# A change to a kernel

A Trainium2 kernel in raw Bass. Each change is traced through the code before it is run; then its result is given, and at the end why.

## The inputs

From the reference program:

~~~python
D_MODEL = 1024
BATCH = 1
SEQ = 512
DEPTH = 2
H_ATTN = 8
D_ATTN = 64
ATTN_QK = H_ATTN * 2 * D_ATTN
ATTN_V = H_ATTN * 2 * D_ATTN
Q_BLOCK = 128
N_BUCKETS = 32
MAX_DISTANCE = 128
H_MLSTM = 4
DK_MLSTM = 128
DV_MLSTM = 256
MLSTM_QK = H_MLSTM * DK_MLSTM
MLSTM_V = H_MLSTM * DV_MLSTM
N_MLSTM_GATES = 4
CONV_WIDTH = 3
MLSTM_CHUNK = 64
D_FF = ((8 * D_MODEL // 3 + 255) // 256) * 256
EPS = 1e-6
SPLIT_SIZES = (ATTN_QK, ATTN_QK, ATTN_V, MLSTM_QK, MLSTM_QK, MLSTM_V, MLSTM_V,
               N_MLSTM_GATES * H_MLSTM, D_MODEL, D_MODEL)
D_IN = 2 * ATTN_QK + ATTN_V + 2 * MLSTM_QK + 2 * MLSTM_V + N_MLSTM_GATES * H_MLSTM + 2 * D_MODEL
kernel_name = 'hybrid_diffattn_mlstm_encoder'
_drawn_inputs = setup_inputs
def setup_inputs(seed: int = 0) -> dict:
    key = jax.random.key(seed)
    ks = jax.random.split(key, 24)
    nrm = jax.random.normal
    D = D_MODEL
    def gain(k, n):
        return 1.0 + 0.05 * nrm(k, (DEPTH, n), jnp.float32)
    ib = 0.1 * nrm(ks[13], (DEPTH, 2, H_MLSTM), jnp.float32)
    fb = jnp.linspace(3.0, 6.0, H_MLSTM, dtype=jnp.float32) + 0.1 * nrm(ks[14], (DEPTH, 2, H_MLSTM), jnp.float32)
    return {
        'x': nrm(ks[0], (BATCH, SEQ, D), jnp.float32),
        'rel_bias': 0.5 * nrm(ks[1], (N_BUCKETS, H_ATTN), jnp.float32),
        'ln_mix_pre': gain(ks[2], D),
        'ln_mix_post': gain(ks[3], D),
        'ln_ffn_pre': gain(ks[4], D),
        'ln_ffn_post': gain(ks[5], D),
        'w_in': nrm(ks[6], (DEPTH, D, D_IN), jnp.float32) * D ** -0.5,
        'lambda_q1': 0.1 * nrm(ks[7], (DEPTH, D_ATTN), jnp.float32),
        'lambda_k1': 0.1 * nrm(ks[8], (DEPTH, D_ATTN), jnp.float32),
        'lambda_q2': 0.1 * nrm(ks[9], (DEPTH, D_ATTN), jnp.float32),
        'lambda_k2': 0.1 * nrm(ks[10], (DEPTH, D_ATTN), jnp.float32),
        'attn_subln': gain(ks[11], 2 * D_ATTN),
        'mlstm_conv': nrm(ks[12], (DEPTH, CONV_WIDTH, 2 * MLSTM_QK), jnp.float32) * CONV_WIDTH ** -0.5,
        'mlstm_gate_bias': jnp.concatenate([ib, fb], axis=1),
        'mlstm_norm': gain(ks[15], MLSTM_V),
        'w_branch_attn': nrm(ks[16], (DEPTH, ATTN_V, D), jnp.float32) * ATTN_V ** -0.5,
        'w_branch_mlstm': nrm(ks[17], (DEPTH, MLSTM_V, D), jnp.float32) * MLSTM_V ** -0.5,
        'w_out': nrm(ks[18], (DEPTH, D, D), jnp.float32) * D ** -0.5,
        'w_gate_up': nrm(ks[19], (DEPTH, D, 2 * D_FF), jnp.float32) * D ** -0.5,
        'w_down': nrm(ks[20], (DEPTH, D_FF, D), jnp.float32) * D_FF ** -0.5,
    }
def setup_inputs(seed=0):
    import zlib
    import numpy as np
    out = dict(_drawn_inputs(seed))
    spreads = {}
    factors = {'lambda_q2': 3.392}
    for name, (base, spread) in spreads.items():
        noise = np.random.default_rng([zlib.crc32(name.encode()), seed]).standard_normal(out[name].shape)
        drawn = base * np.exp(spread * noise) if base else spread * noise
        out[name] = __import__('jax').numpy.asarray(drawn.astype(out[name].dtype))
    for name, factor in factors.items():
        out[name] = (out[name] * factor).astype(out[name].dtype)
    return out
~~~

## The kernel

This version passes the check below. Parts that the changes do not touch are left out, as marked.

~~~python
import math
from contextlib import ExitStack, contextmanager
import concourse.bass as bass
from concourse import mybir
F32 = mybir.dt.float32
F32R = mybir.dt.float32r
ALU = mybir.AluOpType
ACT = mybir.ActivationFunctionType
P = 128
D = 1024
T = 512
KC = D // P
TB = T // P
HA = 8
DA = 64
HM = 4
DK = 128
DV = 256
DFF = 2816
FC = DFF // P
# ... lines 21 to 24 left out
U_GATE = 0
U_ATT = U_GATE + 2
U_MLSTM = U_ATT + 3 * HA
U_MERGE = U_MLSTM + 6 * HM
U_OUT = U_MERGE + 4 * KC
U_FFN = U_OUT + KC
U_DOWN = U_FFN + 2 * FC
UNITS = U_DOWN + 3 * KC
RAW_SLOTS = 4
SPLIT_SLOTS = 2
# ... lines 35 to 42 left out
TOEP_SIZE = (P + 1) * 2 * T
class Count:
    def __init__(self):
        self.base, self.k = 0, 0
    def next(self, n=1):
        self.k += n
        return self.base + self.k
    def now(self):
        return self.base + self.k
# ... lines 52 to 62 left out
def hybrid_encoder(nc, depth, x_in, stream, small_in, rel_in, onehot_in, rows_dram, toep_dram, out):
    ctx = ExitStack()
    with ctx:
        sem = lambda name: ctx.enter_context(nc.semaphore(name))
        free = [nc.sbuf_base + (-nc.sbuf_base) % 64]
        def place(name, shape, dt, at=None):
            n = 4
            for s in shape[1:]:
                n *= s
            n += -n % 64
            off = free[0] if at is None else at
            if at is None:
                free[0] += n
            return nc.alloc_sbuf_tensor_at(name, shape, dt, offset=off), off + n
        def new(name, shape, dt=F32):
            return place(name, shape, dt)[0]
        ident = new("ident", [P, P])
        ones = new("ones", [P, T])
# ... lines 81 to 83 left out
        mask_fw = new("mask_fw", [P, P])
        mask_bw = new("mask_bw", [P, P])
        small_all = new("small_all", [P, depth, SMALL])
        small = new("small", [P, SMALL])
        lam = new("lam", [P, 8])
        raw = [new(f"raw{i}", [P, D]) for i in range(RAW_SLOTS)]
        w_hi = [new(f"w_hi{i}", [P, D], F32R) for i in range(SPLIT_SLOTS)]
        w_lo = [new(f"w_lo{i}", [P, D], F32R) for i in range(SPLIT_SLOTS)]
        x = new("x", [P, KC, T])
        h_at = free[0]
        h_hi = new("h_hi", [P, KC, T], F32R)
        h_lo = new("h_lo", [P, KC, T], F32R)
        y, _ = place("y", [P, KC, T], F32, h_at)
# ... lines 97 to 102 stand in the diff
        m_at = free[0]
        m_hi = new("m_hi", [P, KC, T], F32R)
        m_lo = new("m_lo", [P, KC, T], F32R)
# ... lines 106 to 109 left out
        s_tile = [new(f"s{i}", [P, T]) for i in range(8)]
        q_t = [new(f"q_t{i}", [P, T]) for i in range(2)]
# ... lines 112 to 118 stand in the diff
        for i in range(2):
            t_, at = place(f"v_tok{i}", [P, TB, P], F32, at)
            v_tok.append(t_)
# ... lines 122 to 127 stand in the diff
        at = work_at
        gates = []
# ... lines 130 to 133 left out
        at = work_at
# ... lines 135 to 138 left out
        masked, masked_at = [], at
# ... lines 140 to 142 left out
        qm, at = place("qm", [P, T], F32, at)
        km, at = place("km", [P, T], F32, at)
# ... lines 145 to 148 left out
        vm, at = place("vm", [P, TB, DV + 1], F32, at)
# ... lines 150 to 153 left out
        hm, at = place("hm", [P, TB, DV], F32, at)
        hp, at = place("hp", [P, 8], F32, at)
        hg, at = place("hg", [P, 2, 2, TB], F32, at)
        sel, at = place("sel", [P, 2, P], F32, at)
        dn, at = place("dn", [P, 4, TB], F32, at)
        assert at <= nc.sbuf_usable_end, at
        free[0] = max(free[0], at)
        at = work_at
        g_hi, at = place("g_hi", [P, KC, T], F32R, at)
        g_lo, at = place("g_lo", [P, KC, T], F32R, at)
# ... lines 164 to 169 left out
        f_hi, at = place("f_hi", [P, FC, T], F32R, mix_at)
        f_lo, at = place("f_lo", [P, FC, T], F32R, at)
        sil = []
        for i in range(2):
            t_, at = place(f"sil{i}", [P, T], F32, at)
            sil.append(t_)
        pf, at = place("pf", [P, T], F32, at)
# ... lines 177 to 183 stand in the diff
        oa = ctx.enter_context(nc.psum_tensor("oa", [P, T], F32))
        mi = ctx.enter_context(nc.psum_tensor("mi", [P, T], F32))
        s_raw = [sem(f"raw_full{i}") for i in range(RAW_SLOTS)]
        s_hi = sem("w_hi_done")
        s_split = sem("w_split_done")
        s_unit = [sem(f"unit_done{i}") for i in range(2)]
        s_pj_free = [sem(f"pj_free{i}") for i in range(2)]
        s_sc_free = [sem(f"sc_free{i}") for i in range(2)]
        s_tp_free = [sem(f"tp_free{i}") for i in range(2)]
        s_oa_free = sem("oa_free")
        s_mi_free = sem("mi_free")
# ... lines 195 to 200 stand in the diff
        s_sq = sem("square_ready")
        s_squsd = sem("square_summed")
# ... lines 203 to 205 left out
        s_h = sem("h_chunk_ready")
        s_act = sem("act_chain")
        s_dve = sem("dve_chain")
# ... lines 209 to 220 left out
        s_vtr = sem("v_transposed")
        s_vtok = sem("v_tokens_ready")
        s_sc = sem("scores_done")
        s_max = sem("row_max_ready")
        s_exp = sem("exp_ready")
        s_a = sem("a_ready")
        s_atr = sem("a_transposed")
        s_at = sem("a_t_ready")
        s_pv = sem("pv_done")
        s_sqa = sem("head_square_ready")
        s_ssa = sem("head_square_summed")
        s_ra = sem("head_rinv_ready")
        s_ao = sem("head_output_ready")
        s_hpar = sem("mlstm_head_params_ready")
        s_bc = sem("stabiliser_broadcast")
        s_mask = sem("masked_ready")
        s_dexp = sem("decay_ready")
        s_cv = sem("conv_ready")
        s_qm = sem("silu_ready")
# ... lines 240 to 251 left out
        s_sg = sem("merge_sigmoid_ready")
        s_mg = sem("merged_ready")
# ... lines 254 to 259 stand in the diff
        block = ctx.enter_context(nc.Block())
        @block.sync
# ... lines 262 to 267 stand in the diff
                    sp.dma_start(raw[s][:], stream[bass.ds(i * RAW_SLOTS + s, 1), :, :].rearrange("a p n -> (a p) n")).then_inc(s_raw[s], 16)
        @block.gpsimd
        def _(pool):
            pool.memset(ident[:], 0.0).then_inc(s_pool, 1)
            pool.memset(mask_fw[:], 0.0).then_inc(s_pool, 1)
            pool.memset(mask_bw[:], 0.0).then_inc(s_pool, 1)
            pool.memset(ones[:], 1.0).then_inc(s_const, 1)
# ... lines 275 to 301 left out
        def _(pe):
            pj_use = [Count(), Count()]
            sc_use = [Count(), Count()]
            tp_use = [Count(), Count()]
            oa_use, mi_use = Count(), Count()
# ... lines 307 to 313 stand in the diff
            pe.wait_ge(s_in, 64)
            for i in range(2):
# ... lines 316 to 351 stand in the diff
            def taken(bank):
# ... lines 353 to 382 stand in the diff
                         oa_use: 2, mi_use: 2, hparn: 1, qmn: 1, vmtokn: 2, amn: 1, hnn: 1}
            per_layer = {pj_use[0]: 71, pj_use[1]: 71,
# ... lines 385 to 391 stand in the diff
                pe.wait_ge(s_lam_in, lamn.next())
# ... lines 393 to 401 stand in the diff
                    pe.wait_ge(s_ready, cnt.next())
# ... lines 403 to 429 stand in the diff
                        taken(e)
                        for j in range(TB):
                            mm = pe.transpose(tp[e][:, j * P:(j + 1) * P], vm_t[e][:, j * P:(j + 1) * P], ident[:])
                        mm.then_inc(s_vmtr, 1)
                    pe.wait_ge(s_qm, qmn.next())
                    for jb in range(TB):
                        pe.wait_ge(s_sc_free[jb % 2], sc_use[jb % 2].next())
# ... lines 437 to 453 left out
                    for e in range(2):
                        pe.wait_ge(s_sc_free[e], sc_use[e].next())
                        for tb in range(TB):
                            mm = pe.transpose(sc[e][:, tb * P:(tb + 1) * P], hm[:, tb, e * P:(e + 1) * P], ident[:])
                        mm.then_inc(s_htr, 1)
                mon.next(2 * HM)
                with loop(pe, KC, {pj_use[0]: 2, pj_use[1]: 2}) as i:
                    tile(l, U_MERGE, h_hi, h_lo, i * 4)
                    tile(l, U_MERGE + 1, h_hi, h_lo, i * 4)
                    pe.wait_ge(s_mo, mon.now())
                    tile(l, U_MERGE + 2, a_hi, a_lo, i * 4)
                    tile(l, U_MERGE + 3, m_hi, m_lo, i * 4)
# ... lines 466 to 478 stand in the diff
                pe.wait_ge(s_ff, ffn.next(FC))
                for j in range(KC):
                    pe.wait_ge(s_pj_free[j % 2], pj_use[j % 2].next())
# ... lines 482 to 490 stand in the diff
            def link(ins):
# ... lines 492 to 497 stand in the diff
            act.dma_start(relt[:], rel_in).then_inc(s_in, 16)
            act.dma_start(small_all[:], small_in.rearrange("l p c -> p l c")).then_inc(s_in, 16)
            act.wait_ge(s_const, 7)
            for i in range(2):
# ... lines 502 to 513 stand in the diff
                act.activation(sq[k % 2][:], src, ACT.Square).then_inc(s_sq, 1)
            def rinv_from_mi(width, ready):
                link(act.activation(rinv[:], mi[:], ACT.Ln, scale=1.0 / width, bias=eps[:]))
                act.sem_inc(s_mi_free, 1)
                act.activation(rinv[:], rinv[:], ACT.Exp, scale=-0.5).then_inc(ready, 1)
            def norm_before():
                for k in range(KC):
                    act.wait_ge(s_x, xn.next())
                    square(x[:, k, :], k)
                act.wait_ge(s_squsd, squsd.next(KC))
                rinv_from_mi(D, s_rinv)
                for k in range(KC):
                    act.wait_ge(s_hf, hfn.next())
                    act.activation(h_hi[:, k, :], hf[k % 3][:], ACT.Copy).then_inc(s_hhi, 1)
# ... lines 528 to 535 stand in the diff
                ins = act.activation(dst, pj[u % 2][:], func, scale=scale, bias=bias_ap)
                if done is None:
                    ins.then_inc(s_pj_free[u % 2], 1)
                else:
                    link(ins)
                    act.sem_inc(s_pj_free[u % 2], 1)
                    act.sem_inc(done, 1)
            def load_bias(h, passed, b):
                act.dma_start(bias[b][:], toep_dram[bass.ds(passed + h, 1), P - 1:P - 1 + P * 2 * T].rearrange(
                    "a (p n) -> (a p) n", p=P)[:, 0:TOEP]).then_inc(s_bias[b], 16)
            tpi = [0]
            def from_tp(dst, done, cnt, s_full):
# ... lines 548 to 552 left out
                act.sem_inc(done, 1)
            def qkv(l, h, extra):
                p = h % 2
                u = U_ATT + 3 * h
                evac(l, u, extra, q_t[p][:], scale=DA ** -0.5)
                evac(l, u + 1, extra, k_t[p][:])
                evac(l, u + 2, extra, v_t[:])
            def v_tokens(p):
# ... lines 561 to 567 stand in the diff
                act.wait_ge(s_lam_sum, lamn.next())
                link(act.activation(lam[:, 2:4], mi[:, 0:2], ACT.Exp))
                act.sem_inc(s_mi_free, 1)
                act.sem_inc(s_lam_exp, 1)
# ... lines 572 to 574 left out
                link(act.activation(g_abs[:], g_f[:], ACT.Abs))
                link(act.activation(g_abs[:], g_abs[:], ACT.Exp, scale=-1.0))
# ... lines 577 to 613 stand in the diff
                        act.wait_ge(s_mask, maskn.next())
                        for jb in range(TB):
# ... lines 616 to 619 left out
                            if rest.stop > rest.start:
                                act.activation(tile_[:, rest], tp[d][:, rest], ACT.Exp, bias=b)
                            last = act.activation(tile_[:, me], masked[d][:, jb, :], ACT.Exp, bias=b)
# ... lines 623 to 632 stand in the diff
                        act.wait_ge(s_vmtr, vmtrn.next())
                        link(act.activation(vm[:, :, e * P:(e + 1) * P],
                                            tp[e][:].rearrange("p (b n) -> p b n", b=TB), ACT.Copy))
                        act.sem_inc(s_tp_free[e], 1)
                        act.sem_inc(s_vmtok, 1)
                    evac(l, U_MLSTM + 4, h * 3, sig_o[0][:], func=ACT.Sigmoid)
                    for tb in range(TB):
                        act.wait_ge(s_hm, hmn.next())
                        last = act.activation(sq[tb // 2][:, tb % 2 * DV:(tb % 2 + 1) * DV], hm[:, tb, :], ACT.Square, accum_out=dn[:, 2, tb:tb + 1])
# ... lines 642 to 658 left out
            act.wait_ge(s_x, xn.next(KC))
# ... lines 660 to 662 left out
        def _(dve):
            chain = Count()
            def link(ins):
# ... lines 666 to 672 stand in the diff
                return t_[:, bass.ds(i, 1), :].rearrange("p a t -> p (a t)")
            def norm_before(g):
                dve.wait_ge(s_rinv, rinvn.next())
                def low(k):
                    dve.wait_ge(s_hhi, hhin.next())
                    dve.tensor_tensor(h_lo[:, k, :], hf[k % 3][:], h_hi[:, k, :].bitcast(F32),
                                      ALU.subtract).then_inc(s_h, 1)
                for k in range(KC):
                    if k >= 3:
                        dve.wait_ge(s_h, hn.next())
                    dve.scalar_tensor_tensor(out=hf[k % 3][:], in0=x[:, k, :], scalar=small[:, g + k:g + k + 1],
                                             in1=rinv[:], op0=ALU.mult, op1=ALU.mult).then_inc(s_hf, 1)
# ... lines 685 to 688 left out
            def norm_after(l, last_units, g):
                for j, u in enumerate(last_units):
                    dve.wait_ge(s_unit[u % 2], unit(l, u))
# ... lines 692 to 707 stand in the diff
            with loop(dve, depth, per_layer) as l:
                link(dve.tensor_scalar(small[:], small_all[:, bass.ds(l, 1), :].rearrange("p a c -> p (a c)"),
                                       1.0, None, ALU.mult))
                dve.tensor_tensor(lam[:, 0:2], small[:, C_LQ1:C_LQ1 + 2], small[:, C_LK1:C_LK1 + 2],
                                  ALU.mult).then_inc(s_lam_in, 1)
# ... lines 713 to 728 left out
                dve.tensor_tensor(g_fm[:], cum_f[:], m_run[:], ALU.add).then_inc(s_gfm, 1)
                dve.tensor_scalar(neg_m[:], m_run[:], -1.0, None, ALU.mult).then_inc(s_grel, 1)
# ... lines 731 to 739 stand in the diff
                        dve.memset(junk[:], 0.0)
                        link(dve.tensor_tensor_reduce(out=s_tile[t][:], in0=sc[t % 2][:],
                                                      in1=bias[b][:, T - P - qb * P:2 * T - P - qb * P],
                                                      scale=1.0, scalar=-3e38, op0=ALU.add, op1=ALU.max,
                                                      accum_out=stat[:, 0, t:t + 1]))
# ... lines 745 to 772 stand in the diff
                        for d in range(2):
                            dve.tensor_scalar(hg[:, g, d, :], src[:, :, bass.ds(h + 32 * d, 1)].rearrange("p b a -> p (b a)"),
                                              1.0, None, ALU.mult)
                    dve.memset(vm[:, :, DV:DV + 1], 1.0)
# ... lines 777 to 787 stand in the diff
                        link(dve.tensor_scalar(cv[:], bank[:], hp[:, 3 * j + 1:3 * j + 2], None, ALU.mult))
                        link(dve.scalar_tensor_tensor(out=cv[:, 1:T], in0=bank[:, 0:T - 1], scalar=hp[:, 3 * j:3 * j + 1],
                                                      in1=cv[:, 1:T], op0=ALU.mult, op1=ALU.add))
                        link(dve.scalar_tensor_tensor(out=cv[:, 0:T - 1], in0=bank[:, 1:T],
                                                      scalar=hp[:, 3 * j + 2:3 * j + 3],
# ... lines 793 to 798 stand in the diff
                        for d in range(2):
                            r = slice(jb * P, T) if d == 0 else slice(0, (jb + 1) * P)
                            t_ = d_tile[4 * d + jb]
                            last = dve.scalar_tensor_tensor(out=t_[:, r], in0=sc[jb % 2][:, r], scalar=DK ** -0.5,
                                                            in1=t_[:, r], op0=ALU.mult, op1=ALU.mult)
                        if jb < TB - 1:
                            last.then_inc(s_sc_free[jb % 2], 1)
# ... lines 806 to 808 left out
                    for tb in range(TB):
                        dve.wait_ge(s_num, numn.next(2))
                        f, b_ = (oa, mi) if tb % 2 == 0 else (tp[0], tp[1])
                        for d, bank in enumerate((f, b_)):
                            last = dve.tensor_scalar(dn[:, d, tb:tb + 1], bank[:, DV:DV + 1], -1.0,
# ... lines 814 to 941 left out
    rows_dram = nc.dram_tensor("rows_scratch", (HA, 2 * T), F32, kind="Internal").ap()
    toep_dram = nc.dram_tensor("toeplitz_scratch", (HA, TOEP_SIZE), F32, kind="Internal").ap()
# ... lines 944 to 947 left out
~~~

## The check

Each version is built for the chip and then run in the instruction-level simulator with its race detector on. The run must end, and the outputs must be finite and agree with the reference within bounds. A version can fail by a data race, a semaphore race, a deadlock, NaN or inf, wrong values, a read of memory that it has not written, or a refusal by the build. The simulator fills memory that was never written with NaN and refuses most reads of bytes that still belong to an earlier tile. The race detector takes semaphore waits and drains, with what follows from them, as order. Queue order serves between TensorE's matmuls and transposes, except in the row-tile case below; on another engine it does not order a compute instruction's write after an earlier compute instruction's read, whatever the distance. It also counts as data races, when nothing orders them, two engines on one PSUM bank and 32-partition quadrant, reads included; two matmuls from different row tiles of one tiling mode into one bank and quadrant; and two Pool instructions in which different Q7 cores both read or both write the same 16 partitions, the cores being counted from each operand's start partition. A wait on an engine's compute instruction covers its earlier compute instructions. Most reads of SBUF or PSUM bytes last written under another tensor's name are refused, padding included.

## Change 1, to the kernel above

~~~diff
--- before.py
+++ after.py
@@ -97,6 +97,7 @@
         sq = [new(f"sq{i}", [P, T]) for i in range(2)]
         hf = [new(f"hf{i}", [P, T]) for i in range(3)]
         rinv = new("rinv", [P, T])
+        acc = hf[2]
         mix_at = free[0]
         a_hi = new("a_hi", [P, KC, T], F32R)
         a_lo = new("a_lo", [P, KC, T], F32R)
@@ -112,7 +113,7 @@
         k_t = [new(f"k_t{i}", [P, T]) for i in range(2)]
         v_t = new("v_t", [P, T])
         sqa = new("sqa", [P, T])
-        stat = new("stat", [P, 4, 8])
+        stat = new("stat", [P, 5, 8])
         junk = new("junk", [P, 1])
         at = m_at
         v_tok, a_t, bias = [], [], []
@@ -122,6 +123,7 @@
         for i in range(TB):
             t_, at = place(f"a_t{i}", [P, T], F32, at)
             a_t.append(t_)
+        rows_at = at
         for i in range(2):
             t_, at = place(f"bias{i}", [P, TOEP], F32, at)
             bias.append(t_)
@@ -177,7 +179,7 @@
         assert at <= nc.sbuf_usable_end, at
         onehot, at = place("onehot", [N_BUCKETS, 2 * T], F32, work_at)
         relt, at = place("relt", [N_BUCKETS, HA], F32, at)
-        rows, at = place("rows", [HA, 2 * T], F32, at)
+        rows, _ = place("rows", [HA, 2 * T], F32, rows_at)
         pj = [ctx.enter_context(nc.psum_tensor(f"pj{i}", [P, T], F32)) for i in range(2)]
         sc = [ctx.enter_context(nc.psum_tensor(f"sc{i}", [P, T], F32)) for i in range(2)]
         tp = [ctx.enter_context(nc.psum_tensor(f"tp{i}", [P, T], F32)) for i in range(2)]
@@ -195,6 +197,7 @@
         s_const = sem("const_done")
         s_in = sem("inputs_in")
         s_rel = sem("rel_rows_done")
+        s_rows = sem("rows_copied")
         s_rowd = sem("rows_in_dram")
         s_toep = sem("toeplitz_in_dram")
         s_x = sem("x_chunk_ready")
@@ -254,6 +257,10 @@
         s_sil = sem("silu_gate_ready")
         s_ff = sem("ffn_chunk_ready")
         s_y = sem("y_ready")
+        s_sqy = sem("output_square_ready")
+        s_sqacc = sem("output_square_added")
+        s_acc = sem("output_squares_ready")
+        s_accsum = sem("output_squares_summed")
         s_out = sem("out_written")
         def unit(l, u, extra=0):
             return l * (UNITS // 2) + (u // 2 + 1) + extra
@@ -262,6 +269,12 @@
         def _(sp):
             for s in range(RAW_SLOTS):
                 sp.dma_start(raw[s][:], stream[s]).then_inc(s_raw[s], 16)
+            sp.wait_ge(s_rows, 1)
+            sp.dma_start(rows_dram, rows[:]).then_inc(s_rowd, 16)
+            sp.wait_ge(s_rowd, 16)
+            for h in range(HA):
+                skew = bass.AP(toep_dram.tensor, h * TOEP_SIZE, [[2 * T + 1, P], [1, 2 * T]])
+                sp.dma_start(skew, rows_dram[h:h + 1, :].to_broadcast([P, 2 * T])).then_inc(s_toep, 16)
             with sp.Fori(1, depth * UNITS // RAW_SLOTS) as i:
                 for s in range(RAW_SLOTS):
                     sp.wait_ge(s_split, i * RAW_SLOTS + (s + 1 - RAW_SLOTS))
@@ -307,7 +320,7 @@
             sqn, hn, vtokn, an, atn, sqan = (Count() for _ in range(6))
             lamn, greln, gemn = Count(), Count(), Count()
             hparn, qmn, vmtokn, amn, hnn = (Count() for _ in range(5))
-            mon, mgn, ffn = Count(), Count(), Count()
+            mon, mgn, ffn, accn = Count(), Count(), Count(), Count()
             for s in [*s_pj_free, *s_sc_free, *s_tp_free, s_oa_free, s_mi_free]:
                 pe.sem_inc(s, 1)
             pe.wait_ge(s_const, 7)
@@ -316,36 +329,49 @@
                 pe.wait_ge(s_sc_free[i], sc_use[i].next())
                 mm = pe.matmul(sc[i][0:HA, :], relt[:], onehot[:, i * T:(i + 1) * T], start=True, stop=True)
                 mm.then_inc(s_rel, 1)
-            def product(l, u, uoff, bank, hi, lo, blocks, k0=0, first=True, last=True, chunk_wait=None):
+            def block_product(bank, b, k, hi, lo, kk, first, last):
+                w = slice(k * P, (k + 1) * P)
+                pe.matmul(pj[bank][:], w_hi[b][:, w], hi[:, kk, :], start=first, stop=False)
+                pe.matmul(pj[bank][:], w_hi[b][:, w], lo[:, kk, :], start=False, stop=False)
+                return pe.matmul(pj[bank][:], w_lo[b][:, w], hi[:, kk, :], start=False, stop=last)
+            def product(l, u, uoff, bank, hi, lo, blocks, k0=0, first=True, last=True, at_chunk=None, chunk0=0):
                 b = u % 2
                 pe.wait_ge(s_split, l * UNITS + uoff + (u + 1))
                 for k in range(blocks):
-                    if chunk_wait is not None:
-                        pe.wait_ge(s_h, chunk_wait.next())
-                    w = slice(k * P, (k + 1) * P)
-                    pe.matmul(pj[bank][:], w_hi[b][:, w], hi[:, k0 + k, :], start=first and k == 0, stop=False)
-                    pe.matmul(pj[bank][:], w_hi[b][:, w], lo[:, k0 + k, :], start=False, stop=False)
-                    mm = pe.matmul(pj[bank][:], w_lo[b][:, w], hi[:, k0 + k, :], start=False,
-                                   stop=last and k == blocks - 1)
+                    for work in (at_chunk or {}).get(chunk0 + k, ()):
+                        work()
+                    mm = block_product(bank, b, k, hi, lo, k0 + k, first and k == 0, last and k == blocks - 1)
                 mm.then_inc(s_unit[b], 1)
-            def tile(l, u, hi, lo, uoff=0, chunk_wait=None):
+            def tile(l, u, hi, lo, uoff=0, at_chunk=None, chunk0=0):
                 pe.wait_ge(s_pj_free[u % 2], pj_use[u % 2].next())
-                product(l, u, uoff, u % 2, hi, lo, KC, chunk_wait=chunk_wait)
-            def sum_square(k, sqn):
+                product(l, u, uoff, u % 2, hi, lo, KC, at_chunk=at_chunk, chunk0=chunk0)
+            def tile_pair(l, u):
+                for d in range(2):
+                    pe.wait_ge(s_pj_free[d], pj_use[d].next())
+                    pe.wait_ge(s_split, l * UNITS + (u + d + 1))
+                for k in range(KC):
+                    pe.wait_ge(s_h, hn.next())
+                    for d in range(2):
+                        mm = block_product(d, d, k, h_hi, h_lo, k, k == 0, k == KC - 1)
+                        if k == KC - 1:
+                            mm.then_inc(s_unit[d], 1)
+            def sum_square(k):
                 if k == 0:
                     pe.wait_ge(s_mi_free, mi_use.next())
                 pe.wait_ge(s_sq, sqn.next())
                 pe.matmul(mi[:], ones[:, 0:P], sq[k % 2][:], start=k == 0, stop=k == KC - 1).then_inc(s_squsd, 1)
-            def proj(l, h, hoff=0):
+            def sum_output():
+                pe.wait_ge(s_acc, accn.next())
+                pe.wait_ge(s_mi_free, mi_use.next())
+                pe.matmul(mi[:], ones[:, 0:P], acc[:], start=True, stop=True).then_inc(s_accsum, 1)
+            def proj(l, h, hoff=0, at_chunk=None):
                 for j in range(3):
-                    tile(l, U_ATT + 3 * h + j, h_hi, h_lo, 3 * hoff)
+                    tile(l, U_ATT + 3 * h + j, h_hi, h_lo, 3 * hoff, at_chunk, j * KC)
             tpi = [0]
-            def transpose4(srcs, done, ready, ready_sem):
+            def transpose4(srcs, done):
                 b = tpi[0] % 2
                 tpi[0] += 1
                 pe.wait_ge(s_tp_free[b], tp_use[b].next())
-                if ready_sem is not None:
-                    pe.wait_ge(ready_sem, ready)
                 for j, src in enumerate(srcs):
                     mm = pe.transpose(tp[b][:, j * P:(j + 1) * P], src, ident[:])
                 mm.then_inc(done, 1)
@@ -353,30 +379,45 @@
                 pe.wait_ge(s_pj_free[bank], pj_use[bank].now() + 1)
             def v_transpose(h):
                 taken(h % 2)
-                transpose4([v_t[:, j * P:(j + 1) * P] for j in range(TB)], s_vtr, None, None)
-            def scores(p):
-                taken(0)
-                taken(1)
-                for t in range(8):
-                    qb, c = t // 2, t % 2
-                    pe.wait_ge(s_sc_free[t % 2], sc_use[t % 2].next())
+                transpose4([v_t[:, j * P:(j + 1) * P] for j in range(TB)], s_vtr)
+            def scores(p, qb):
+                for c in range(2):
+                    pe.wait_ge(s_sc_free[c], sc_use[c].next())
                     r = slice(c * DA, (c + 1) * DA)
-                    pe.matmul(sc[t % 2][:], q_t[p][r, qb * P:(qb + 1) * P], k_t[p][r, :],
+                    pe.matmul(sc[c][:], q_t[p][r, qb * P:(qb + 1) * P], k_t[p][r, :],
                               start=True, stop=True).then_inc(s_sc, 1)
-            def attend(p):
-                for kb in range(TB):
-                    transpose4([s_tile[2 * qb][:, kb * P:(kb + 1) * P] for qb in range(TB)], s_atr,
-                               an.next(TB) if kb == 0 else None, s_a if kb == 0 else None)
-                pe.wait_ge(s_vtok, vtokn.next())
-                pe.wait_ge(s_oa_free, oa_use.next())
-                for kb in range(TB):
-                    pe.wait_ge(s_at, atn.next())
-                    mm = pe.matmul(oa[:], v_tok[p][:, kb, :], a_t[kb][:], start=kb == 0, stop=kb == TB - 1)
-                mm.then_inc(s_pv, 1)
+            def a_transpose(kb):
+                if kb == 0:
+                    pe.wait_ge(s_a, an.next(TB))
+                transpose4([s_tile[2 * qb][:, kb * P:(kb + 1) * P] for qb in range(TB)], s_atr)
+            def values(p, kb):
+                if kb == 0:
+                    pe.wait_ge(s_vtok, vtokn.next())
+                    pe.wait_ge(s_oa_free, oa_use.next())
+                pe.wait_ge(s_at, atn.next())
+                mm = pe.matmul(oa[:], v_tok[p][:, kb, :], a_t[kb][:], start=kb == 0, stop=kb == TB - 1)
+                if kb == TB - 1:
+                    mm.then_inc(s_pv, 1)
             def head_sum():
                 pe.wait_ge(s_sqa, sqan.next())
                 pe.wait_ge(s_mi_free, mi_use.next())
                 pe.matmul(mi[:], ones[:, 0:P], sqa[:], start=True, stop=True).then_inc(s_ssa, 1)
+            def step(l, h, hoff=0, before=True):
+                p = h % 2
+                at = {2: [lambda: v_transpose(h)]}
+                for qb in range(TB):
+                    at.setdefault(8 + 4 * qb, []).append(lambda qb=qb: scores(p, qb))
+                if before:
+                    for kb in range(TB):
+                        at.setdefault(4 + kb, []).append(lambda kb=kb: a_transpose(kb))
+                        at.setdefault(6 + kb, []).append(lambda kb=kb: values(1 - p, kb))
+                    at[14] = [head_sum]
+                if h < HA - 1:
+                    proj(l, h + 1, hoff, at)
+                else:
+                    for c in sorted(at):
+                        for work in at[c]:
+                            work()
             per_pair = {pj_use[0]: 3, pj_use[1]: 3, sc_use[0]: 8, sc_use[1]: 8, tp_use[0]: 5, tp_use[1]: 5,
                         oa_use: 2, mi_use: 2, vtokn: 2, an: 8, atn: 8, sqan: 2}
             per_mlstm = {pj_use[0]: 3, pj_use[1]: 3, sc_use[0]: 3, sc_use[1]: 3, tp_use[0]: 4, tp_use[1]: 4,
@@ -385,7 +426,7 @@
                          sc_use[0]: 32 + 4 * 3 + 1, sc_use[1]: 32 + 4 * 3 + 1,
                          tp_use[0]: 20 + 4 * 4, tp_use[1]: 20 + 4 * 4,
                          oa_use: 8 + 4 * 2, mi_use: 4 + 1 + 8 + 4 * 2,
-                         sqn: 32, hn: 16, vtokn: 8, an: 32, atn: 32, sqan: 8, lamn: 1,
+                         sqn: 16, accn: 2, hn: 16, vtokn: 8, an: 32, atn: 32, sqan: 8, lamn: 1,
                          greln: 1, gemn: 1, hparn: 4, qmn: 4, vmtokn: 8, amn: 4, hnn: 4,
                          mon: 8, mgn: 8, ffn: FC}
             with loop(pe, depth, per_layer) as l:
@@ -393,9 +434,8 @@
                 pe.wait_ge(s_mi_free, mi_use.next())
                 pe.matmul(mi[:, 0:2], ones[:, 0:P], lam[:, 0:2], start=True, stop=True).then_inc(s_lam_sum, 1)
                 for k in range(KC):
-                    sum_square(k, sqn)
-                tile(l, U_GATE, h_hi, h_lo, chunk_wait=hn)
-                tile(l, U_GATE + 1, h_hi, h_lo)
+                    sum_square(k)
+                tile_pair(l, U_GATE)
                 proj(l, 0)
                 for i, (src, s_ready, cnt) in enumerate([(g_rel, s_grel, greln), (g_abs, s_gem, gemn)]):
                     pe.wait_ge(s_sc_free[i], sc_use[i].next())
@@ -403,27 +443,24 @@
                     for j in range(TB):
                         mm = pe.transpose(sc[i][:, j * P:(j + 1) * P], src[:, j * P:(j + 1) * P], ident[:])
                     mm.then_inc(s_gtr, 1)
-                v_transpose(0)
-                def step(h, hoff, more):
-                    p = h % 2
-                    scores(p)
-                    if more:
-                        proj(l, h + 1, hoff)
-                    attend(p)
-                    if more:
-                        v_transpose(h + 1)
-                    head_sum()
+                step(l, 0, before=False)
                 with loop(pe, HA // 2 - 1, per_pair) as i:
-                    step(0, i * 2, True)
-                    step(1, i * 2, True)
-                step(HA - 2, 0, True)
-                step(HA - 1, 0, False)
+                    step(l, 1, i * 2)
+                    step(l, 2, i * 2)
+                step(l, HA - 1)
+                for kb in range(TB):
+                    a_transpose(kb)
+                for kb in range(TB):
+                    values(1, kb)
+                head_sum()
                 with loop(pe, HM, per_mlstm) as h:
+                    for j in range(2):
+                        tile(l, U_MLSTM + j, h_hi, h_lo, h * 6)
                     pe.wait_ge(s_hpar, hparn.next())
                     for d, bank in enumerate(tp):
                         pe.wait_ge(s_tp_free[d], tp_use[d].next())
                         pe.matmul(bank[:], sel[:, d, :], neg_m[:], start=True, stop=True).then_inc(s_bc, 1)
-                    for j in range(4):
+                    for j in range(2, 4):
                         tile(l, U_MLSTM + j, h_hi, h_lo, h * 6)
                     for e in range(2):
                         pe.wait_ge(s_tp_free[e], tp_use[e].next())
@@ -466,13 +503,10 @@
                 pe.wait_ge(s_mg, mgn.next(8))
                 for j in range(KC):
                     tile(l, U_OUT + j, g_hi, g_lo)
-                    if j >= 1:
-                        sum_square(j - 1, sqn)
-                sum_square(KC - 1, sqn)
+                sum_output()
                 for k in range(KC):
-                    sum_square(k, sqn)
-                tile(l, U_FFN, h_hi, h_lo, chunk_wait=hn)
-                tile(l, U_FFN + 1, h_hi, h_lo)
+                    sum_square(k)
+                tile_pair(l, U_FFN)
                 with loop(pe, FC - 1, {pj_use[0]: 1, pj_use[1]: 1}) as i:
                     tile(l, U_FFN + 2, h_hi, h_lo, i * 2)
                     tile(l, U_FFN + 3, h_hi, h_lo, i * 2)
@@ -482,9 +516,7 @@
                     for part, blocks in enumerate((8, 8, FC - 16)):
                         product(l, U_DOWN + 3 * j + part, 0, j % 2, f_hi, f_lo, blocks, 8 * part,
                                 part == 0, part == 2)
-                    if j >= 1:
-                        sum_square(j - 1, sqn)
-                sum_square(KC - 1, sqn)
+                sum_output()
         @block.scalar
         def _(act):
             chain = Count()
@@ -492,6 +524,7 @@
                 ins.then_inc(s_act, 1)
                 act.wait_ge(s_act, chain.next())
             squsd, xn, hfn, lamn, gfmn, vtrn, maxn, atrn, pvn, ssan, aon = (Count() for _ in range(11))
+            sqaccn, accsumn = Count(), Count()
             hparn, bcn, maskn, cvn, vmtrn, hmn, mon, mgn, ffn, yn = (Count() for _ in range(10))
             act.dma_start(x[:], x_in.rearrange("(k p) t -> p k t", p=P)).then_inc(s_in, 16)
             act.dma_start(onehot[:], onehot_in).then_inc(s_in, 16)
@@ -502,12 +535,7 @@
                 act.wait_ge(s_rel, i + 1)
                 link(act.activation(rows[:, i * T:(i + 1) * T], sc[i][0:HA, :], ACT.Copy))
                 act.sem_inc(s_sc_free[i], 1)
-            act.dma_start(rows_dram, rows[:]).then_inc(s_rowd, 16)
-            act.wait_ge(s_rowd, 16)
-            for h in range(HA):
-                skew = bass.AP(toep_dram.tensor, h * TOEP_SIZE, [[2 * T + 1, P], [1, 2 * T]])
-                act.dma_start(skew, rows_dram[h:h + 1, :].to_broadcast([P, 2 * T])).then_inc(s_toep, 16)
-            act.wait_ge(s_toep, 16 * HA)
+            act.sem_inc(s_rows, 1)
             def square(src, k):
                 if k >= 2:
                     act.wait_ge(s_squsd, squsd.now() + (k - 1))
@@ -528,8 +556,11 @@
             def norm_after():
                 for j in range(KC):
                     act.wait_ge(s_y, yn.next())
-                    square(y[:, j, :], j)
-                act.wait_ge(s_squsd, squsd.next(KC))
+                    if j >= 2:
+                        act.wait_ge(s_sqacc, sqaccn.now() + (j - 1))
+                    act.activation(sq[j % 2][:], y[:, j, :], ACT.Square).then_inc(s_sqy, 1)
+                sqaccn.next(KC)
+                act.wait_ge(s_accsum, accsumn.next())
                 rinv_from_mi(D, s_rinv)
             def evac(l, u, extra, dst, done=None, func=ACT.Copy, scale=1.0, bias_ap=0.0):
                 act.wait_ge(s_unit[u % 2], unit(l, u, extra))
@@ -561,7 +592,7 @@
                 from_tp(v_tok[p][:].rearrange("p b n -> p (b n)"), s_vtok, vtrn, s_vtr)
             per_pair = {chain: 2 * (1 + 4 + 1), maxn: 16, vtrn: 2, atrn: 8, pvn: 2, ssan: 2, aon: 2}
             per_mlstm = {chain: 7, hparn: 1, bcn: 2, maskn: 2, cvn: 2, vmtrn: 2, hmn: TB, mon: 2}
-            per_layer = {chain: 84, squsd: 32, xn: 16, hfn: 16, lamn: 1,
+            per_layer = {chain: 84, squsd: 16, sqaccn: 16, accsumn: 2, xn: 16, hfn: 16, lamn: 1,
                          gfmn: 1, vtrn: 8, maxn: 64, atrn: 32, pvn: 8, ssan: 8, aon: 8, hparn: 4, bcn: 8, maskn: 8,
                          cvn: 8, vmtrn: 8, hmn: 4 * TB, mon: 8, mgn: 8, ffn: FC, yn: 16}
             with loop(act, depth, per_layer) as l:
@@ -577,37 +608,60 @@
                 act.activation(g_abs[:], g_abs[:], ACT.Ln, bias=one[:]).then_inc(s_gln, 1)
                 act.wait_ge(s_gfm, gfmn.next())
                 act.activation(g_abs[:], g_fm[:], ACT.Exp, scale=-1.0).then_inc(s_gem, 1)
+                act.wait_ge(s_toep, 16 * HA)
                 load_bias(0, 0, 0)
-                load_bias(1, 0, 1)
                 qkv(l, 0, 0)
-                v_tokens(0)
-                def step(h, passed, more, bias_more):
+                def step(h, pairs=0, before=True):
                     p = h % 2
-                    for t in range(8):
+                    u = U_ATT + 3 * (h + 1)
+                    def exp(t):
                         act.wait_ge(s_max, maxn.next())
                         act.activation(s_tile[t][:], s_tile[t][:], ACT.Exp, bias=stat[:, 1, t:t + 1],
                                        accum_out=stat[:, 2, t:t + 1]).then_inc(s_exp, 1)
-                    if bias_more:
-                        load_bias(h + 2, passed, p)
-                    if more:
-                        qkv(l, h + 1, passed // 2 * 3 if isinstance(passed, int) else pairs[0] * 3)
+                    if h < HA - 1:
+                        load_bias(h + 1, pairs * 2, 1 - p)
+                    v_tokens(p)
+                    if before:
+                        values_in()
+                    if h < HA - 1:
+                        evac(l, u, pairs * 3, q_t[1 - p][:], scale=DA ** -0.5)
+                    if before:
+                        head_square()
+                    for t in range(4):
+                        exp(t)
+                    if before:
+                        head_rinv()
+                    if h < HA - 1:
+                        evac(l, u + 1, pairs * 3, k_t[1 - p][:])
+                    for t in range(4, 8):
+                        exp(t)
+                    if h < HA - 1:
+                        evac(l, u + 2, pairs * 3, v_t[:])
+                    if before:
+                        act.wait_ge(s_ao, aon.next())
+                def values_in():
                     for kb in range(TB):
                         from_tp(a_t[kb][:], s_at, atrn, s_atr)
+                def head_square():
                     act.wait_ge(s_pv, pvn.next())
                     act.activation(sqa[:], oa[:], ACT.Square).then_inc(s_sqa, 1)
-                    if more:
-                        v_tokens(1 - p)
+                def head_rinv():
                     act.wait_ge(s_ssa, ssan.next())
                     rinv_from_mi(2 * DA, s_ra)
-                    act.wait_ge(s_ao, aon.next())
-                pairs = [0]
+                step(0, before=False)
                 with loop(act, HA // 2 - 1, per_pair) as i:
-                    pairs[0] = i
-                    step(0, i * 2, True, True)
-                    step(1, i * 2, True, True)
-                step(HA - 2, 0, True, False)
-                step(HA - 1, 0, False, False)
+                    step(1, i)
+                    step(2, i)
+                step(HA - 1)
+                values_in()
+                head_square()
+                head_rinv()
+                act.wait_ge(s_ao, aon.next())
                 with loop(act, HM, per_mlstm) as h:
+                    for qk in (qm, km):
+                        act.wait_ge(s_cv, cvn.next())
+                        last = act.activation(qk[:], qk[:], ACT.Silu)
+                    last.then_inc(s_qm, 1)
                     act.wait_ge(s_hpar, hparn.next())
                     for d in range(2):
                         act.wait_ge(s_bc, bcn.next())
@@ -623,10 +677,6 @@
                         link(last)
                         act.sem_inc(s_tp_free[d], 1)
                         act.sem_inc(s_dexp, 1)
-                    for qk in (qm, km):
-                        act.wait_ge(s_cv, cvn.next())
-                        last = act.activation(qk[:], qk[:], ACT.Silu)
-                    last.then_inc(s_qm, 1)
                     evac(l, U_MLSTM + 2, h * 3, vm_t[0][:])
                     evac(l, U_MLSTM + 3, h * 3, vm_t[1][:])
                     for e in range(2):
@@ -666,7 +716,7 @@
                 ins.then_inc(s_dve, 1)
                 dve.wait_ge(s_dve, chain.next())
             rinvn, hhin, gln, gtr, scn, expn, ran, lamn, gifn = (Count() for _ in range(9))
-            hn = Count()
+            hn, sqyn, atrn = Count(), Count(), Count()
             biasn = [Count(), Count()]
             bcn, dexpn, stn, numn, rmn, htrn, son, sgn, siln = (Count() for _ in range(9))
             def at(t_, i):
@@ -692,16 +742,23 @@
                     link(dve.tensor_scalar(y[:, j, :], pj[j % 2][:], 1.0, None, ALU.mult))
                     dve.sem_inc(s_pj_free[j % 2], 1)
                     dve.sem_inc(s_y, 1)
+                    dve.wait_ge(s_sqy, sqyn.next())
+                    if j == 0:
+                        link(dve.tensor_scalar(acc[:], sq[0][:], 1.0, None, ALU.mult))
+                    else:
+                        link(dve.tensor_tensor(acc[:], acc[:], sq[j % 2][:], ALU.add))
+                    dve.sem_inc(s_sqacc, 1)
+                dve.sem_inc(s_acc, 1)
                 dve.wait_ge(s_rinv, rinvn.next())
                 for k in range(KC):
                     link(dve.scalar_tensor_tensor(out=hf[k % 2][:], in0=y[:, k, :], scalar=small[:, g + k:g + k + 1],
                                                   in1=rinv[:], op0=ALU.mult, op1=ALU.mult))
                     dve.tensor_tensor(x[:, k, :], x[:, k, :], hf[k % 2][:], ALU.add).then_inc(s_x, 1)
-            per_pair = {chain: 2 * (8 + 2 + 4 + 2), scn: 16, expn: 16, ran: 2, biasn[0]: 16, biasn[1]: 16}
-            per_mlstm = {chain: 3 * 2 + 1 + 5 * 4 + 2 * 2, bcn: 2, dexpn: 2, stn: 4, numn: 8, rmn: 1, htrn: 2, son: 1}
-            per_layer = {chain: 391, rinvn: 4, hhin: 16, gln: 1, gtr: 2, scn: 64, expn: 64, ran: 8, lamn: 1, gifn: 1,
+            per_pair = {chain: 2 * (8 + 3 * 4 + 2), scn: 16, expn: 16, ran: 2, atrn: 8, biasn[0]: 16, biasn[1]: 16}
+            per_mlstm = {chain: 1 + 3 * 2 + 1 + 5 * 4 + 2 * 2, bcn: 2, dexpn: 2, stn: 4, numn: 8, rmn: 1, htrn: 2, son: 1}
+            per_layer = {chain: 459, rinvn: 4, hhin: 16, gln: 1, gtr: 2, scn: 64, expn: 64, ran: 8, lamn: 1, gifn: 1,
                          biasn[0]: 64, biasn[1]: 64, bcn: 8, dexpn: 8, stn: 16, numn: 32, rmn: 4, htrn: 8,
-                         son: 4, sgn: 16, siln: FC, hn: 16}
+                         son: 4, sgn: 16, siln: FC, hn: 16, sqyn: 16, atrn: 28}
             dve.wait_ge(s_const, 7)
             dve.wait_ge(s_in, 64)
             dve.sem_inc(s_x, KC)
@@ -731,9 +788,29 @@
                 for i, dst in enumerate((gcol, ecol)):
                     dve.wait_ge(s_gtr, gtr.next())
                     dve.tensor_copy(dst[:].rearrange("p b n -> p (b n)"), sc[i][:]).then_inc(s_sc_free[i], 1)
-                def step(h, passed):
+                def combine(qb):
+                    p0, p1 = s_tile[2 * qb], s_tile[2 * qb + 1]
+                    dve.wait_ge(s_exp, expn.next(2))
+                    link(dve.reciprocal(stat[:, 3, 2 * qb:2 * qb + 2], stat[:, 2, 2 * qb:2 * qb + 2]))
+                    link(dve.tensor_scalar(stat[:, 4, qb:qb + 1], stat[:, 3, 2 * qb + 1:2 * qb + 2], lam[:, 5:6],
+                                           None, ALU.mult))
+                    link(dve.tensor_scalar(p1[:], p1[:], stat[:, 4, qb:qb + 1], None, ALU.mult))
+                    dve.scalar_tensor_tensor(out=p0[:], in0=p0[:], scalar=stat[:, 3, 2 * qb:2 * qb + 1],
+                                             in1=p1[:], op0=ALU.mult, op1=ALU.add).then_inc(s_a, 1)
+                def head_output(h):
+                    dve.wait_ge(s_ra, ran.next())
+                    dve.scalar_tensor_tensor(out=at(a_hi, h), in0=oa[:], scalar=lam[:, 6:7], in1=rinv[:],
+                                             op0=ALU.mult, op1=ALU.mult)
+                    link(dve.scalar_tensor_tensor(out=hf[0][:], in0=oa[:], scalar=lam[:, 6:7], in1=rinv[:],
+                                                  op0=ALU.mult, op1=ALU.mult))
+                    dve.sem_inc(s_oa_free, 1)
+                    link(dve.tensor_tensor(at(a_lo, h), hf[0][:], at(a_hi, h).bitcast(F32), ALU.subtract))
+                    dve.sem_inc(s_ao, 1)
+                def step(h, passed=0, before=True):
                     b = h % 2
                     dve.wait_ge(s_bias[b], biasn[b].next(16))
+                    if before:
+                        dve.wait_ge(s_atr, atrn.next(TB))
                     for t in range(8):
                         qb = t // 2
                         dve.wait_ge(s_sc, scn.next())
@@ -745,28 +822,17 @@
                         dve.sem_inc(s_sc_free[t % 2], 1)
                         dve.tensor_scalar(stat[:, 1, t:t + 1], stat[:, 0, t:t + 1], -1.0, None,
                                           ALU.mult).then_inc(s_max, 1)
-                    dve.wait_ge(s_exp, expn.next(8))
-                    link(dve.reciprocal(stat[:, 3, :], stat[:, 2, :]))
-                    link(dve.tensor_scalar(stat[:, 1, 0:TB], stat[:, 3, 1:8:2], lam[:, 5:6], None, ALU.mult))
-                    for qb in range(TB):
-                        p0, p1 = s_tile[2 * qb], s_tile[2 * qb + 1]
-                        link(dve.tensor_scalar(p1[:], p1[:], stat[:, 1, qb:qb + 1], None, ALU.mult))
-                        dve.scalar_tensor_tensor(out=p0[:], in0=p0[:], scalar=stat[:, 3, 2 * qb:2 * qb + 1],
-                                                 in1=p1[:], op0=ALU.mult, op1=ALU.add).then_inc(s_a, 1)
-                    dve.wait_ge(s_ra, ran.next())
-                    dve.scalar_tensor_tensor(out=at(a_hi, passed + h), in0=oa[:], scalar=lam[:, 6:7], in1=rinv[:],
-                                             op0=ALU.mult, op1=ALU.mult)
-                    link(dve.scalar_tensor_tensor(out=hf[0][:], in0=oa[:], scalar=lam[:, 6:7], in1=rinv[:],
-                                                  op0=ALU.mult, op1=ALU.mult))
-                    dve.sem_inc(s_oa_free, 1)
-                    link(dve.tensor_tensor(at(a_lo, passed + h), hf[0][:], at(a_hi, passed + h).bitcast(F32),
-                                           ALU.subtract))
-                    dve.sem_inc(s_ao, 1)
+                        if t % 2 == 1 and t >= 3:
+                            combine(qb - 1)
+                        if t == 3 and before:
+                            head_output(passed + (h - 1))
+                    combine(TB - 1)
+                step(0, before=False)
                 with loop(dve, HA // 2 - 1, per_pair) as i:
-                    step(0, i * 2)
                     step(1, i * 2)
-                step(HA - 2, 0)
-                step(HA - 1, 0)
+                    step(2, i * 2)
+                step(HA - 1)
+                head_output(HA - 1)
                 with loop(dve, HM, per_mlstm) as h:
                     dve.tensor_scalar(hp[:], small[:, bass.ds(h * 8 + C_HEAD, 8)], 1.0, None, ALU.mult)
                     for g, src in enumerate((gcol, ecol)):
@@ -777,11 +843,8 @@
                     for d in range(2):
                         last = dve.tensor_scalar(sel[:, d, :], ident[:, bass.ds(h + 32 * d, 1)].to_broadcast([P, P]),
                                                  1.0, None, ALU.mult)
-                    last.then_inc(s_hpar, 1)
-                    for d, mask in enumerate((mask_fw, mask_bw)):
-                        dve.wait_ge(s_bc, bcn.next())
-                        dve.tensor_tensor(masked[d][:], tp[d][:].rearrange("p (b n) -> p b n", b=TB),
-                                          mask[:].unsqueeze(1).to_broadcast([P, TB, P]), ALU.add).then_inc(s_mask, 1)
+                    link(last)
+                    dve.sem_inc(s_hpar, 1)
                     for j, cv in enumerate((qm, km)):
                         bank = pj[j]
                         dve.wait_ge(s_unit[j], unit(l, U_MLSTM + j, h * 3))
@@ -793,6 +856,10 @@
                                                       in1=cv[:, 0:T - 1], op0=ALU.mult, op1=ALU.add))
                         dve.sem_inc(s_pj_free[j], 1)
                         dve.sem_inc(s_cv, 1)
+                    for d, mask in enumerate((mask_fw, mask_bw)):
+                        dve.wait_ge(s_bc, bcn.next())
+                        dve.tensor_tensor(masked[d][:], tp[d][:].rearrange("p (b n) -> p b n", b=TB),
+                                          mask[:].unsqueeze(1).to_broadcast([P, TB, P]), ALU.add).then_inc(s_mask, 1)
                     dve.wait_ge(s_dexp, dexpn.next(2))
                     for jb in range(TB):
                         dve.wait_ge(s_st, stn.next())
~~~

### Trace

1. Hunks in order.
- `acc = hf[2]` names an existing tile.
- `stat` gains a fifth row.
- `rows` moves from the work area to `rows_at`, over `bias`.
- New semaphores are `s_rows`, `s_sqy`, `s_sqacc`, `s_acc`, `s_accsum`.
- SP takes the rows and skew DMAs.
- PE gets `block_product`, `tile_pair`, `sum_output`, and a `step` that threads transposes, values and scores into `proj`. MLSTM tiles 0 and 1 move before `s_hpar`.
- ACT drops the DMAs, waits `s_toep` later, reorders `step`, and moves Silu up.
- DVE sums squares into `acc`, adds `combine` and `head_output`, waits `s_atr`, and does the convolution before the masks.

2. Is `rows` safe over `bias`? ACT writes it, links both copies, then runs `act.sem_inc(s_rows, 1)`. SP waits 1, copies, and waits `s_rowd` 16 before the skews read `rows_dram`. ACT reaches `load_bias(0, 0, 0)` only after `s_toep` 128, the total of eight DMAs, so no partial count is used. The Trainium skill's DMA page says only the full increment means landed data, and both waits are full. `rows` is 4096 bytes, starting behind `v_tok` and `a_t`; bias[1] is loaded later still. SP issued four raw slots first, and `s_rel` needs only inputs and constants, so there is no cycle.

3. Is `stat` legal? It has 40 floats, 160 bytes padded to 192, which is 64 bytes of growth. `stat[:, 4, qb]` is written and linked before it is the scalar.

4. Output squares. For j=0, DVE links y and increments `s_y`; ACT squares into sq[0]; DVE waits `s_sqy`, copies to `acc`, links, and increments `s_sqacc`. For j=2, ACT waits `now()+1`, which is DVE's completed read of sq[0]; j=7 waits `now()+6`, the read of sq[1] at j=5. `s_acc` comes after a link, PE reads `acc`, and ACT waits `s_accsum` before `mi`. Does DVE's write of `acc` follow its own old reads of hf[2]? `low(5)` read it in norm_before, and many linked instructions stand between. The next norm's hf[2] write waits `s_rinv`, which follows PE's read. Later squares into sq follow `s_accsum`, hence DVE's last read. `mi_use` stays 4+1+8+8, with two sums of each kind.

5. `tile_pair`: U_GATE is 0 and U_FFN is 2+24+24+32+8=90, both even, so banks and weight slots match d. Eight `hn` waits twice give 16. The two open groups are in different banks, so neither clears the other's written bits. The split wait u+d+1 matches the old one.

6. Middle head h on PE: c2 `v_transpose(h)`, c4-7 transposes of h-1, c6-9 values, c8/12/16/20 scores, c14 `head_sum`. At c8 the list order is scores(0), then values(2). `scores` lost `taken(0)` and `taken(1)`. Are q_t and k_t ready? `v_transpose` waits `pj_free[h%2]` at `now()+1`; the v unit is 4+3h, parity h%2, and ACT evacuates q, k, v in that order, so the v increment covers both. At c2 only bank (h+1)%2 has been taken, so the count is right.

7. Overwrites by ACT at head h. q_t[1-p] is last read by scores(h-1), issued before the unit ACT waits on. v_t: `v_tokens(p)` waits `s_vtr` first. v_tok[p] and a_t were last read by values(h-2), covered by `s_pv` in step h-1. bias[1-p]: exp(7) of h-1 waited for the max that follows DVE's last linked read. Loop trip i=2 loads 2i+2=6 and 2i+3=7, with biases 0 and 1.

8. Deadlock walk. ACT copies v, then four a_t, then evacuates q after c7. values(3) at c9 gives `s_pv`, and sqa is written. DVE does t=0..3 from scores at c8 and c12, then `combine(0)` needs exps 0 and 1, which ACT issues. `head_output(h-1)` needs `s_ra`: ACT's `head_rinv` follows exp 3 and needs c14, and PE reaches c14 since t=0,1 freed sc. Then c16 needs q's bank, already evacuated. Exps 4-7 follow evac k (unit complete after c15), combine(1) to combine(3) follow, and evac v meets c23. ACT's `s_ao` comes from `head_output`. Head 7 without a projection runs the same sorted keys; the tail uses `values(1, kb)`, correct parity. There is no cycle.

9. Transpose bank parity: step 0 has one, steps 1-7 five each, tail four: 40. The ACT order is v then four a, the same as PE. A loop trip has ten, even.

10. DVE `atrn` is 28 per layer while `s_atr` rises 32. Does layer 1 race? Step 1 there waits 28+4=32, already reached, whereas head 0's transposes bring 36. So that wait guards nothing. The first s_tile write, however, follows `dve.wait_ge(s_sc, scn.next())`, and PE issues head 1's first score at c8 after a_transpose at c4-7. A wait on PE's score covers those transposes. The lag grows by four per layer and can never block; increments all come from one ordered engine.

11. `combine` hazards: expn takes 2 four times, the links number 3 each, and p1 is rescaled and linked before p0 reads it. p1's next write comes after further links. stat row 1 is rewritten for the next head after all exps were waited. `oa_free` follows a link covering both reads, and ACT's square of `oa` precedes `s_ra`. rinv is rewritten only after `s_ao`.

12. DVE chain: heads 16 to 22 add 48, MLSTM adds 4, norms add 16; 391+68=459. ACT: per head 1+4+1 links, 84 unchanged. Head indices `passed + (h - 1)` give 2i, 2i+1, then 6, and 7 in the tail.

13. MLSTM: `link(last)` covers hp before the convolution reads it. qm is rewritten after `s_unit[0]` of a tile PE issued after the previous head's reads. PE does tiles 0 and 1, waits hpar, broadcasts, and tiles 2 and 3 wait on pj freed by the convolution, which needs only tiles 0 and 1. ACT's Silu needs `s_cv`, then the masks; DVE's masks wait `s_bc`, with nothing from Silu between. The placements at `masked_at` are partly left out, but masked's write and its exps keep their order against the later evacuations.

14. Forecast: no printed line yields a fault. The riskiest access is DVE's s_tile write in layer 1 with a lagging `s_atr` count; the `s_sc` wait closes it. Remaining risk lies in omitted placements and counters. A pass is expected.

Verdict before the run: it passes the check (chance of passing: 83 in 100).

### Result

The version passed the check.

## Why change 1 passed

A near version failed with a data race:

~~~text
RaceCondition: Single-core race (core 0)
READ(hp_134) without proper synchronization with prior op WRITE(hp_134) which is DVE instruction #440, but this READ is only synchronized with DVE instructions through #439.
Prior Instruction I-4337 : DVE TensorScalarPtr out=[dt.float32@hp_134_set:[[8, 128], [1, 8]]] in=[dt.float32@small_57_set:R[DVE_tmp_4344][[73, 128], [1, 8]], 1] op0=AluOpType.mult reverse0=False op1=AluOpType.bypass reverse1=False apply_transpose=False is_tensor_scalar_addr=False is_scalar_tensor_tensor=False is_tensor_tensor_scan=False negate_second_output=False 
[cut]
~~~

From that version to this one:

~~~diff
--- before.py
+++ after.py
@@ -756,6 +756,6 @@
                     dve.tensor_tensor(x[:, k, :], x[:, k, :], hf[k % 2][:], ALU.add).then_inc(s_x, 1)
             per_pair = {chain: 2 * (8 + 3 * 4 + 2), scn: 16, expn: 16, ran: 2, atrn: 8, biasn[0]: 16, biasn[1]: 16}
-            per_mlstm = {chain: 3 * 2 + 1 + 5 * 4 + 2 * 2, bcn: 2, dexpn: 2, stn: 4, numn: 8, rmn: 1, htrn: 2, son: 1}
-            per_layer = {chain: 455, rinvn: 4, hhin: 16, gln: 1, gtr: 2, scn: 64, expn: 64, ran: 8, lamn: 1, gifn: 1,
+            per_mlstm = {chain: 1 + 3 * 2 + 1 + 5 * 4 + 2 * 2, bcn: 2, dexpn: 2, stn: 4, numn: 8, rmn: 1, htrn: 2, son: 1}
+            per_layer = {chain: 459, rinvn: 4, hhin: 16, gln: 1, gtr: 2, scn: 64, expn: 64, ran: 8, lamn: 1, gifn: 1,
                          biasn[0]: 64, biasn[1]: 64, bcn: 8, dexpn: 8, stn: 16, numn: 32, rmn: 4, htrn: 8,
                          son: 4, sgn: 16, siln: FC, hn: 16, sqyn: 16, atrn: 28}
@@ -844,5 +844,6 @@
                         last = dve.tensor_scalar(sel[:, d, :], ident[:, bass.ds(h + 32 * d, 1)].to_broadcast([P, P]),
                                                  1.0, None, ALU.mult)
-                    last.then_inc(s_hpar, 1)
+                    link(last)
+                    dve.sem_inc(s_hpar, 1)
                     for j, cv in enumerate((qm, km)):
                         bank = pj[j]
~~~

The easiest break is in the MLSTM head loop. DVE writes `hp`, and the convolution reads it as a pointer scalar in `link(dve.tensor_scalar(cv[:], bank[:], hp[:, 3 * j + 1:3 * j + 2], ...))`.

In the kernel before the change the masks stood between. `dve.wait_ge(s_bc, bcn.next())` waited on PE, and PE had waited on `s_hpar`, so the wait covered the write of `hp`. The change moves the masks behind the convolution. The remaining `s_unit` wait is on tiles 0 and 1, which PE now issues before its `s_hpar` wait, so it says nothing of `hp`.

The near version has `last.then_inc(s_hpar, 1)` and fails: the READ of `hp` is synchronized only through DVE #439, while the WRITE is #440. The reader is not named; it is likely that first convolution op. This version has `link(last)`, whose DVE wait covers all earlier DVE work, then `dve.sem_inc(s_hpar, 1)`. The counts follow: one link per head, four per layer, 455 to 459.

The rule, from the message and the check: DVE queue order alone does not make this read safe. The VectorE page says the same for a chip, but also that one intervening DVE op removed the stale read. Seven stand here (four `hg`, one memset, two `sel`), so harm on a chip is not run.

The trace in hindsight. Step 13 decided it: it names `link(last)` as covering `hp` before the convolution reads it, which is the line the near version lacked. Step 12 recounts the chain correctly: 48 + 4 + 16 = 68, and 391 + 68 = 459. Step 14 ranks the lagging `s_atr` count as the riskiest place; that count does lag (28 against 32 per layer) and the `s_sc` wait closes it, but the near failure lay at `hp`. Step 13's remark on `masked_at` rests partly on left-out placements; the pass settles that doubt for the simulator only.

To carry over. When a block holding a cross-engine wait is moved behind a same-engine reader on DVE, check which wait now covers the reader's scalar operand, and add any new link to the per-loop and per-layer counts.
